# A change to a kernel

A Trainium2 kernel in Tile for eight cores. Each change is traced through the code before it is run; then its result is given, and at the end why.

## The inputs

From the reference program:

~~~python
D_MODEL = 1024
BATCH = 1
SEQ = 2048
DEPTH = 2
HGRN_HEADS = 4
HGRN_KEY = 128
HGRN_VAL = 128
HGRN_KW = HGRN_HEADS * HGRN_KEY
HGRN_VW = HGRN_HEADS * HGRN_VAL
HGRN_CHUNK = 64
POOL_WINDOWS = (2, 4, 8, 16)
POOL_GROUP = 128
POOL_WIDTH = POOL_GROUP * len(POOL_WINDOWS)
FOX_HEADS = 16
FOX_HEAD_DIM = 64
FOX_WIDTH = FOX_HEADS * FOX_HEAD_DIM
FOX_BLOCK = 128
EVEN_IN = 2 * HGRN_KW + 2 * HGRN_VW + 2 * POOL_WIDTH
EVEN_MIX = HGRN_VW + POOL_WIDTH
ODD_IN = 4 * FOX_WIDTH + FOX_HEADS
N_EVEN = (DEPTH + 1) // 2
N_ODD = DEPTH // 2
EPS = 1e-6
kernel_name = 'hybrid_hgrn2_pool_fox_adaln'
_drawn_inputs = setup_float32
def setup_float32(seed: int = 0) -> dict:
    key = jax.random.key(0)
    ks = jax.random.split(key, 16)
    nrm = jax.random.normal
    f32 = jnp.float32
    return {
        'x': nrm(ks[0], (BATCH, SEQ, D_MODEL), f32),
        'c': nrm(ks[1], (BATCH, D_MODEL), f32),
        'norm_g': 1.0 + 0.05 * nrm(ks[2], (DEPTH, D_MODEL), f32),
        'ada_w': 0.5 * D_MODEL ** -0.5 * nrm(ks[3], (DEPTH, D_MODEL, 3 * D_MODEL), f32),
        'ada_b': 0.02 * nrm(ks[4], (DEPTH, 3 * D_MODEL), f32),
        'hgrn_lb': 0.1 * nrm(ks[5], (DEPTH + 1, HGRN_KW), f32),
        'even_w_in': D_MODEL ** -0.5 * nrm(ks[6], (N_EVEN, D_MODEL, EVEN_IN), f32),
        'hgrn_onorm_g': 1.0 + 0.05 * nrm(ks[7], (N_EVEN, HGRN_VW), f32),
        'pool_w': POOL_GROUP ** -0.5 * nrm(ks[8], (N_EVEN, len(POOL_WINDOWS), POOL_GROUP, POOL_GROUP), f32),
        'pool_scale': 1.0 + 0.05 * nrm(ks[9], (N_EVEN, POOL_WIDTH), f32),
        'even_w_out': EVEN_MIX ** -0.5 * nrm(ks[10], (N_EVEN, EVEN_MIX, D_MODEL), f32),
        'odd_w_in': D_MODEL ** -0.5 * nrm(ks[11], (N_ODD, D_MODEL, ODD_IN), f32),
        'fox_b_f': jax.random.uniform(ks[12], (N_ODD, FOX_HEADS), f32, 1.0, 4.0),
        'fox_qnorm_g': 1.0 + 0.05 * nrm(ks[13], (N_ODD, FOX_HEAD_DIM), f32),
        'fox_knorm_g': 1.0 + 0.05 * nrm(ks[14], (N_ODD, FOX_HEAD_DIM), f32),
        'odd_w_out': FOX_WIDTH ** -0.5 * nrm(ks[15], (N_ODD, FOX_WIDTH, D_MODEL), f32),
    }
def setup_float32(seed=0):
    import zlib
    import numpy as np
    out = dict(_drawn_inputs(seed))
    spreads = {}
    factors = {'norm_g': 2.843,
     'ada_b': 3.086,
     'hgrn_lb': 7.319,
     'hgrn_onorm_g': 7.71,
     'pool_scale': 8.0,
     'fox_qnorm_g': 8.0,
     'fox_knorm_g': 8.0}
    for name, (base, spread) in spreads.items():
        noise = np.random.default_rng([zlib.crc32(name.encode()), seed]).standard_normal(out[name].shape)
        drawn = base * np.exp(spread * noise) if base else spread * noise
        out[name] = __import__('jax').numpy.asarray(drawn.astype(out[name].dtype))
    for name, factor in factors.items():
        out[name] = (out[name] * factor).astype(out[name].dtype)
    return out
def setup_inputs():
    return {k: jnp.asarray(v).astype(jnp.bfloat16) for k, v in setup_float32(0).items()}
~~~

## The kernel

This version passes the check below. Parts that the changes do not touch are left out, as marked.

~~~python
import numpy as np
import ml_dtypes
import concourse.bass as bass
from concourse import mybir
from concourse.kernels.custom_comms.mesh import tile_mesh_allgather_device, tile_mesh_alltoall_device
from concourse.libnrt import PhysicalAddress, get_dma_mask_from_physical, logical_to_physical_core_id
F32 = mybir.dt.float32
BF = mybir.dt.bfloat16
FP = mybir.dt.float16
U16 = mybir.dt.uint16
AF = mybir.ActivationFunctionType
ALU = mybir.AluOpType
AX = mybir.AxisListType
EPS = 1e-6
ALL = ("core_a", "core_b", "hbm")
GROUPS = [list(range(8))]
LEVELS = (64, 32, 16)
NIMG = 6
def input_shard_spec():
    return {"ada_w": (None, None, ALL), "ada_b": (None, ALL)}
def _consts():
    p = np.arange(128)[:, None]
# ... lines 23 to 50 left out
def _root_of(arm):
    base = arm.logical - arm.logical % 8
    phys = [logical_to_physical_core_id(base + r, arm.node_id_4) for r in range(8)]
    masks = [get_dma_mask_from_physical(q, phys[0]) for q in phys]
    rank = arm.logical % 8
    return rank, PhysicalAddress.from_phys(phys[0], node_id=arm.node_id_4), masks[rank], sum(m.bit_count() for m in masks)
def kernel(tc, ins, outs):
    nc = tc.nc
    out = outs[0]
    pe, act, dve, pool_e, sp = nc.tensor, nc.scalar, nc.vector, nc.gpsimd, nc.sync
# ... lines 61 to 63 left out
    def seq(after, before, why):
        tc.add_manual_dep(after.ins, before.ins.name,
                          mybir.DependencyInfo(mybir.DependencyClass.NoSync, mybir.DependencyReason.DATA), reason=why)
    big = []
    def big_dma(dst, src, gate=None, **kw):
        d = sp.dma_start(out=dst, in_=src, **kw)
        sync = mybir.DependencyInfo(mybir.DependencyClass.Sync, mybir.DependencyReason.DATA)
        if len(big) >= 3:
            tc.add_manual_dep(d.ins, big[-3].ins.name, sync, reason="window")
        if gate:
            tc.add_manual_dep(d.ins, gate.pop().ins.name, sync, reason="gate")
        big.append(d)
        return d
    pid = sp.partition_id()
    def lnexp(after):
        t = act.preload_act_table_set("natural_log_exp_and_others")
        if after is not None:
            seq(t, after, "table set")
        return t
    lnexp(None)
    with tc.tile_pool(name="keep", bufs=1) as keep:
        wp_cm = tc.tile_pool(name="wp", bufs=1)
        wp = wp_cm.__enter__()
        def wload(src, n=512, gate=None):
            t = wp.tile([128, 8, n], BF, name="wcol", bufs=8)
            v = src.rearrange("(k p) c -> p k c", p=128)
            for kh in range(2):
                big_dma(t[:, kh * 4:kh * 4 + 4, :], v[:, kh * 4:kh * 4 + 4, :], gate=gate)
            return t
        xa = keep.tile([128, 2, 1024], BF, name="xa")
        xh = keep.tile([16, 1024], BF, name="xh")
        x2 = ins["x"][0]
        ida = keep.tile([128, 256], U16, name="ida")
        img = keep.tile([128, NIMG * 128], U16, name="img_sb")
        tab = keep.tile([128, 80], F32, name="tab_sb")
        prm = keep.tile([64, 128], BF, name="prm")
# ... lines 100 to 102 left out
        def prow(eng, name, ap, n, width=128, off=0):
            nonlocal r0
            eng.dma_start(out=prm[r0:r0 + n, off:off + width], in_=ap)
            rows[name] = r0
            r0 += n
# ... lines 108 to 115 left out
        pool_e.dma_start(out=prm[rows["qg"]:rows["qg"] + 1, 64:128], in_=ins["fox_qnorm_g"][:, :])
        prow(pool_e, "kg", ins["fox_knorm_g"][:, :], 1, 64)
        pool_e.dma_start(out=prm[rows["kg"]:rows["kg"] + 1, 64:128], in_=ins["fox_knorm_g"][:, :])
        prow(pool_e, "bf", ins["fox_b_f"][:, :], 1, 16, 64)
        pool_e.dma_start(out=prm[rows["bf"]:rows["bf"] + 1, 80:96], in_=ins["fox_b_f"][:, :])
# ... lines 121 to 134 left out
        ones_b = keep.tile([128, 128], BF, name="ones_b")
        dve.memset(ones_b[:], 1.0)
        eps_t = keep.tile([128, 1], F32, name="eps_t")
        dve.memset(eps_t[:], EPS)
        prf = keep.tile([128, 64], F32, name="prf")
        modg = [keep.tile([128, 8, 3], F32, name=f"modg{l}") for l in range(2)]
        mod = keep.tile([128, 2, 24], F32, name="mod")
        gs = keep.tile([128, 2, 8], F32, name="gs")
        xT = keep.tile([128, 8, 256], BF, name="xT")
        x1T = keep.tile([128, 8, 256], F32, name="x1T")
        h1T = keep.tile([128, 8, 256], FP, name="h1T")
        xsq = keep.tile([128, 8, 256], BF, name="xsq")
        rb = keep.tile([128, 256], F32, name="rb")
        onesf = keep.tile([128, 256], BF, name="onesf")
        dve.memset(onesf[:], 1.0)
        pw = keep.tile([128, 4, 128], BF, name="pw")
        wfl = keep.tile([128, 8, 32], BF, name="wfl")
        cmask = keep.tile([128, 512], BF, name="cmask")
        dve.memset(cmask[:, 0:384], 0.0)
        gbs = keep.tile([128, 1024], F32, name="gbs")
        w1 = {}
        wo0, wo1 = [], []
        def loads0(after):
            gate = [after]
            for name, off in (("q", 0), ("i", 1024), ("u", 2048), ("gb", 2560), ("ga", 1536)):
                w0[name] = wload(ins["even_w_in"][0, :, off:off + 512], gate=gate)
            big_dma(pw[:], ins["pool_w"][0].rearrange("g c d -> c g d"))
        def loads1(after):
            gate = [after]
            for hf in range(2):
                wo0.append(wload(ins["even_w_out"][0, :, hf * 512:hf * 512 + 512], gate=gate))
            for d in range(2):
                big_dma(wfl[:, :, d * 16:d * 16 + 16], ins["odd_w_in"][0, :, 4096:4112].rearrange("(k p) c -> p k c", p=128), gate=gate,
                        allow_slow_non_contiguous=True)
            for name, off in (("k", 1024), ("q", 0), ("v", 2048), ("g", 3072)):
                w1[name] = [wload(ins["odd_w_in"][0, :, off + hf * 512:off + hf * 512 + 512], gate=gate) for hf in range(2)]
            for hf in range(2):
                wo1.append(wload(ins["odd_w_out"][0, :, hf * 512:hf * 512 + 512]))
        with tc.tile_pool(name="l0", bufs=1) as l0:
            hT = [l0.tile([128, 272], FP, name=f"hT{k}") for k in range(8)]
            psA_cm = tc.psum_pool(name="psA", bufs=1)
            psA = psA_cm.__enter__()
            def bank(tag, shape, dt=F32):
                return psA.tile(shape, dt, name="b" + tag, tag=tag, bufs=2 if tag == "C" else 3)
            with tc.tile_pool(name="xnp", bufs=1) as xnp:
# ... lines 180 to 182 left out
                mps = bank("C", [128, 8])
                tps = [bank("A", [128, 1024], FP) for _ in range(3)]
                ss = xnp.tile([128, 5], F32, name="ss")
                sqj = xnp.tile([128, 1024], BF, name="sqj")
                sqd = xnp.tile([128, 512], BF, name="sqd")
                xhf = xnp.tile([16, 2, 512], BF, name="xhf")
                rinv = xnp.tile([128, 4], F32, name="rinv")
                xn = xnp.tile([128, 2, 1024], FP, name="xn")
                xnh = xnp.tile([16, 1024], FP, name="xnh")
                ex = keep.tile([128, 8], F32, name="ex")
                cond = keep.tile([128, 8], FP, name="cond")
                mmine = keep.tile([128, 2, 3], F32, name="mmine")
                dve.memset(ss[:], 1.0)
                pe.transpose(prt[:, 0:32], prm[0:32, :], ident_b[0:32, 0:32])
                dve.tensor_copy(out=prf[:, 0:32], in_=prt[:, 0:32])
                cfull = prf[:, rows["c"]:rows["c"] + 8]
                act.activation(ex[:], cfull, AF.Exp, scale=-1.0)
                act.dma_start(out=img[:], in_=img_d[:, 256:])
                dve.tensor_scalar(ex[:], ex[:], 1.0e18, 1.0, ALU.min, ALU.add)
                dve.reciprocal(ex[:], ex[:])
                dve.tensor_tensor(cond[:], cfull, ex[:], ALU.mult)
                def ada(l):
                    for j in range(3):
                        for k in range(8):
                            pe.matmul(mps[:, l * 3 + j:l * 3 + j + 1], adw[l][:, k, j * 128:j * 128 + 128], cond[:, k:k + 1],
                                          start=(k == 0), stop=(k == 7))
                    m = dve.tensor_tensor(mmine[:, l, :], mps[:, l * 3:l * 3 + 3], prf[:, rows["ada_b"] + l * 3:rows["ada_b"] + l * 3 + 3], ALU.add)
                    tile_mesh_allgather_device(tc, modg[l][:], mmine[:, l, :], "R p f -> S p R f", replica_groups=GROUPS)
                    return m
                def modulation(l):
                    m = dve.tensor_copy(out=mod[:, l, :].rearrange("p (r j) -> p r j", j=3), in_=modg[l][:])
                    dve.scalar_tensor_tensor(gs[:, l, :], mod[:, l, 8:16], 1.0, prf[:, rows["norm_g"] + 8 * l:rows["norm_g"] + 8 * l + 8],
                                             ALU.add, ALU.mult)
                    return m
                fv = ins["even_w_in"][0, :, 512:1024].rearrange("(k p) c -> p k c", p=128)
                w0["f"] = wp.tile([128, 8, 512], BF, name="wcol", bufs=8)
# ... lines 219 to 222 left out
                def norm_t(a):
                    dve.tensor_scalar(xn[:, a, :], xa[:, a, :], rinv[:, a:a + 1], None, ALU.mult)
                    for k in range(8):
                        o = (k % 3) * 272
                        pe.transpose(tps[k // 3][:, o + 16 + a * 128:o + 144 + a * 128], xn[:, a, k * 128:k * 128 + 128], ident_h)
                act.activation(sqj[:], xa[:, 0, :], AF.Square, accum_out=ss[:, 0:1])
                act.activation(rinv[:, 0:1], ss[:, 0:1], AF.Ln, scale=1.0 / 1024, bias=eps_t[:])
                act.activation(rinv[:, 0:1], rinv[:, 0:1], AF.Exp, scale=-0.5)
                norm_t(0)
                act.activation(xhf[:, 0, :], xh[:, 0:512], AF.Square, accum_out=ss[0:16, 2:3])
                act.activation(sqj[:, 0:512], xa[:, 1, 0:512], AF.Square, accum_out=ss[:, 1:2])
                dve.tensor_tensor_reduce(out=xhf[:, 1, :], in0=xh[:, 512:1024], in1=xh[:, 512:1024], scale=1.0, scalar=0.0,
                                         op0=ALU.mult, op1=ALU.add, accum_out=ss[0:16, 4:5])
                dve.tensor_tensor_reduce(out=sqd[:], in0=xa[:, 1, 512:1024], in1=xa[:, 1, 512:1024], scale=1.0, scalar=0.0,
                                         op0=ALU.mult, op1=ALU.add, accum_out=ss[:, 3:4])
                dve.tensor_tensor(ss[:, 1:3], ss[:, 1:3], ss[:, 3:5], ALU.add)
                act.activation(rinv[:, 1:3], ss[:, 1:3], AF.Ln, scale=1.0 / 1024, bias=eps_t[:])
                act.activation(rinv[:, 1:3], rinv[:, 1:3], AF.Exp, scale=-0.5)
                act.activation(xnh[:, 0:512], xh[:, 0:512], AF.Copy, scale=rinv[0:16, 2:3])
                norm_t(1)
                dve.tensor_scalar(xnh[:, 512:1024], xh[:, 512:1024], rinv[0:16, 2:3], None, ALU.mult)
# ... lines 244 to 249 left out
                for k in range(8):
# ... lines 251 to 253 left out
                    else:
                        act.activation(hT[k][:], tps[k // 3][:, o:o + 272], AF.Identity, bias=mod[:, 0, k:k + 1], scale=gs[:, 0, k:k + 1])
                dve.tensor_copy(out=cmask[:, 384:512], in_=negu)
                dve.tensor_copy(out=prf[:, 32:64], in_=prt[:, 32:64])
                lbp = prf[:, rows["lb"]:rows["lb"] + 12].rearrange("p (l h) -> p l h", h=4)
                lmx = keep.tile([128, 4], F32, name="lmx")
                dve.tensor_tensor(lmx[:], lbp[:, 0, :], lbp[:, 1, :], ALU.max)
                dve.tensor_tensor(lmx[:], lmx[:], lbp[:, 2, :], ALU.max)
                lex = keep.tile([128, 3, 4], F32, name="lex")
                dve.tensor_tensor(lex[:], lbp, lmx[:].unsqueeze(1).to_broadcast([128, 3, 4]), ALU.subtract)
                act.activation(lex[:], lex[:], AF.Exp)
                lsum = keep.tile([128, 4], F32, name="lsum")
# ... lines 266 to 268 left out
                lb = keep.tile([128, 4], F32, name="lb")
                dve.tensor_tensor(lb[:], lex[:, 0, :], lsum[:], ALU.mult)
                omlb = keep.tile([128, 4], F32, name="omlb")
                dve.tensor_scalar(omlb[:], lb[:], -1.0, 1.0, ALU.mult, ALU.add)
                nomlb = keep.tile([128, 4], F32, name="nomlb")
                dve.tensor_scalar(nomlb[:], lb[:], 1.0, -1.0, ALU.mult, ALU.add)
                msf.__exit__(None, None, None)
            sf = l0.tile([128, 4, 256], F32, name="sf")
            sga = l0.tile([128, 4, 256], F32, name="sga")
            sgb = l0.tile([128, 4, 256], F32, name="sgb")
            vv = l0.tile([128, 2, 512], BF, name="vv")
            qq = l0.tile([128, 4, 256], BF, name="qq")
            uu = l0.tile([128, 4, 272], F32, name="uu")
            mixed = l0.tile([128, 8, 256], BF, name="mixed")
            def proj_fm(wt, c2, tag="B"):
                ps = bank(tag, [128, 2, 256])
                for c in range(2):
                    for k in range(8):
                        pe.matmul(ps[:, c, :], wt[:, k, (c2 * 2 + c) * 128:(c2 * 2 + c) * 128 + 128], hT[k][:, 16:272],
                                      start=(k == 0), stop=(k == 7))
                return ps
            def sigmoid(dst, src):
                act.activation(dst, src, AF.Exp, scale=-1.0)
                dve.tensor_scalar(dst, dst, 1.0e18, 1.0, ALU.min, ALU.add)
                act.activation(dst, dst, AF.Ln)
                return act.activation(dst, dst, AF.Exp, scale=-1.0)
            lf = l0.tile([128, 4, 256], F32, name="lf")
            key = l0.tile([128, 4, 256], BF, name="key")
            cum = l0.tile([128, 4, 256], F32, name="cum")
            kd = l0.tile([128, 4, 256], BF, name="kd")
            kdT = l0.tile([128, 8, 128], BF, name="kdT")
            snd = l0.tile([128, 520], BF, name="snd")
            rcv = l0.tile([128, 8, 520], BF, name="rcv")
            SC = l0.tile([128, 8, 128], BF, name="SC")
            XS = l0.tile([128, 4, 128], BF, name="XS")
            xq = l0.tile([128, 4, 256], BF, name="xq")
            xk = l0.tile([128, 4, 256], BF, name="xk")
            qe = l0.tile([128, 4, 256], BF, name="qe")
            W = l0.tile([128, 8, 4], F32, name="W")
            Lm = l0.tile([128, 8, 4], F32, name="Lm")
            Sb = l0.tile([128, 4, 128], BF, name="Sb")
            pl = l0.tile([128, 4, 256], BF, name="pl")
            pool_e.memset(SC[:], 0.0)
            pool_e.memset(W[:], 0.0)
            def flat(t):
                return t[:].rearrange("p h t -> p (h t)")
            def blocks(t, w):
                return flat(t).rearrange("p (b w) -> p b w", w=w)
            def sig_e(dst, src):
                act.activation(dst, src, AF.Exp, scale=-1.0)
            def sig_t(dst):
                dve.tensor_scalar(dst, dst, 1.0e18, 1.0, ALU.min, ALU.add)
            def sig_l(dst):
                act.activation(dst, dst, AF.Ln)
                act.activation(dst, dst, AF.Exp, scale=-1.0)
            def level_diff(eng, hw):
                dl = l0.tile([128, 4, 256], F32, name="dl", bufs=4)
                nb = 1024 // (2 * hw)
                ref = blocks(cum, 2 * hw)[:, :, hw - 1:hw].to_broadcast([128, nb, hw])
                eng.tensor_tensor(blocks(dl, 2 * hw)[:, :, 0:hw], ref, blocks(cum, 2 * hw)[:, :, 0:hw], ALU.subtract)
                eng.tensor_tensor(blocks(dl, 2 * hw)[:, :, hw:], blocks(cum, 2 * hw)[:, :, hw:], ref, ALU.subtract)
                return dl
            def exp_of(src, name, **kw):
                t = l0.tile([128, 4, 256], BF, name=name, tag="ed", bufs=3)
                act.activation(t[:], src, AF.Exp, **kw)
                return t
            def level_x(el, hw):
                xl = l0.tile([128, 4, 256], BF, name="xl", bufs=2)
                dve.tensor_tensor(blocks(xl, 2 * hw)[:, :, 0:hw], blocks(el, 2 * hw)[:, :, 0:hw], blocks(key, 2 * hw)[:, :, 0:hw], ALU.mult)
                dve.tensor_tensor(blocks(xl, 2 * hw)[:, :, hw:], blocks(el, 2 * hw)[:, :, hw:], blocks(qq, 2 * hw)[:, :, hw:], ALU.mult)
                return xl
            def level_mm(lps, xl, hw):
                for b in range(8):
                    o = (b % 2) * 128
                    if hw == 64:
                        xb = xl[:, b // 2, o:o + 128]
                        pe.matmul(lps[b // 4][:, b % 4, :], xb, xb, start=True, stop=True, skip_group_check=True)
                    else:
                        for s in range(0, 128, 2 * hw):
                            pe.matmul(lps[b // 4][s:s + hw, b % 4, s + hw:s + 2 * hw], xl[:, b // 2, o + s:o + s + hw],
                                      xl[:, b // 2, o + s + hw:o + s + 2 * hw], start=True, stop=True, skip_group_check=True,
                                      tile_position=(0, s))
            def mask_in(lps, mask):
                for i2 in range(2):
                    dve.copy_predicated(SC[:, i2 * 4:i2 * 4 + 4, :], mask.unsqueeze(1).to_broadcast([128, 4, 128]), lps[i2][:])
            ups = {}
            def u_mm(c):
                ups[c] = bank("B", [128, 272])
                for k in range(8):
                    pe.matmul(ups[c][:], w0["u"][:, k, c * 128:c * 128 + 128], hT[k][:], start=(k == 0), stop=(k == 7))
            def u_cp(c):
                act.copy(uu[:, c, :], ups[c][:])
# ... lines 361 to 365 left out
            def decay(c2):
                for h in (c2 * 2, c2 * 2 + 1):
                    act.activation(lf[:, h, :], sf[:, h, :], AF.Ln, scale=omlb[:, h:h + 1], bias=lb[:, h:h + 1])
                    dve.tensor_scalar(key[:, h, :], sf[:, h, :], nomlb[:, h:h + 1], omlb[:, h:h + 1], ALU.mult, ALU.add)
                for h in (c2 * 2, c2 * 2 + 1):
                    dve.tensor_tensor_scan(cum[:, h, :], onesf[:], lf[:, h, :], 0.0, ALU.mult, ALU.add)
            def i_proj(a):
                psi = bank("B", [128, 512])
                for k in range(8):
                    pe.matmul(psi[:], hT[k][:, 16 + a * 128:144 + a * 128], w0["i"][:, k, :], start=(k == 0), stop=(k == 7))
                return psi
# ... lines 377 to 394 left out
            ed = l0.tile([128, 4, 256], BF, name="ed", tag="ed", bufs=3)
# ... lines 396 to 423 left out
            db = l0.tile([128, 4, 256], F32, name="dl", bufs=4)
# ... lines 425 to 439 left out
            u_cp(1)
            eb = exp_of(db[:], "eb")
            dve.tensor_tensor(xq[:], eb[:], qq[:], ALU.mult)
            en = exp_of(db[:], "en", scale=-1.0)
            dve.tensor_tensor(xk[:], en[:], key[:], ALU.mult)
            psb = [proj_fm(w0["gb"], 0)]
# ... lines 446 to 451 left out
            for b in range(8):
                sl = slice((b % 2) * 128, (b % 2) * 128 + 128)
                pe.matmul(lps[b // 4][:, b % 4, :], xk[:, b // 2, sl], xq[:, b // 2, sl], start=True, stop=True)
            psb.append(proj_fm(w0["gb"], 1))
            for t in range(2):
                act.copy(xT[:, t * 4:t * 4 + 4, :], txs[t][:].rearrange("p (k t) -> p k t", k=4))
            nxs = []
            cur = uu
            for gi, w in enumerate((2, 4, 8, 16)):
                nx = l0.tile([128, 4, 272], F32, name="nx", tag="dl", bufs=4)
                d = w // 2
                pool_e.tensor_tensor(nx[:, gi:, w - 1:], cur[:, gi:, w - 1:], cur[:, gi:, w - 1 - d:272 - d], ALU.add)
                nxs.append(nx)
                cur = nx
            def pooled(gi):
                nx, w = nxs[gi], 2 << gi
                dve.tensor_tensor(nx[:, gi, 16:32], nx[:, gi, 16:32], tab[:, 16 + 16 * gi:32 + 16 * gi], ALU.mult)
                dve.scalar_tensor_tensor(pl[:, gi, :], nx[:, gi, 16:], 1.0 / w, uu[:, gi, 16:], ALU.mult, ALU.subtract)
            def gmul(sg, psg, c2, prm_name):
                for c in range(2):
                    h = c2 * 2 + c
                    dve.scalar_tensor_tensor(sg[:, h, :], psg[:, c, :], prf[:, rows[prm_name] + h:rows[prm_name] + h + 1],
                                             sg[:, h, :], ALU.mult, ALU.mult)
# ... lines 475 to 488 left out
            for h in range(4):
                hv = slice(h * 128, h * 128 + 128)
                pe.matmul(ops[h // 2][:, h % 2, 0:128], vv[:, 0, hv], SC[:, h * 2, :], start=(h % 2 == 0), stop=False, skip_group_check=True)
                pe.matmul(ops[h // 2][:, h % 2, 128:256], vv[:, 1, hv], SC[:, h * 2 + 1, :], start=False, stop=False, skip_group_check=True)
                pe.matmul(ops[h // 2][:, h % 2, 128:256], vv[:, 0, hv], XS[:, h, :], start=False, stop=False, skip_group_check=True)
            Sps = bank("A", [128, 4, 128])
            psg.append(bank("A", [128, 2, 256]))
            npss = [bank("A", [128, 2, 256]) for _ in range(2)]
            def ga1(c):
                for k in range(8):
                    pe.matmul(psg[1][:, c, :], w0["ga"][:, k, (2 + c) * 128:(2 + c) * 128 + 128], hT[k][:, 16:272],
                              start=(k == 0 and c == 0), stop=(k == 7), skip_group_check=True)
            def enter(h):
                hv = slice(h * 128, h * 128 + 128)
                Wd = l0.tile([128, 7, 128], BF, name="Wd", bufs=2)
                for j in range(7):
                    if h == 2:
                        act.activation(Wd[:, j, :], ident_b, AF.Copy, scale=W[:, j, h:h + 1])
                    else:
                        dve.tensor_scalar(Wd[:, j, :], ident_b, W[:, j, h:h + 1], None, ALU.mult)
                    pe.matmul(Sps[:, h, :], Wd[:, j, :], rcv[:, j, hv], start=(j == 0), stop=(j == 6))
            def pool_out(g2):
                pp = bank("B", [128, 2, 256])
                for c in range(2):
                    pe.matmul(pp[:, c, :], pw[:, g2 * 2 + c, :], pl[:, g2 * 2 + c, :], start=True, stop=True)
                dve.tensor_tensor(mixed[:, 4 + g2 * 2:6 + g2 * 2, :], pp[:], sgb[:, g2 * 2:g2 * 2 + 2, :], ALU.mult)
            orr = l0.tile([128, 4, 256], F32, name="dl", bufs=4)
            def orms(c2):
                o = orr[:, c2 * 2:c2 * 2 + 2, :]
                act.activation(o, npss[c2][:], AF.Ln, scale=1.0 / 128, bias=eps_t[:])
                act.activation(o, o, AF.Exp, scale=-0.5)
            def mix1(c2):
                for c in range(2):
                    h = c2 * 2 + c
                    dve.scalar_tensor_tensor(orr[:, h, :], ops[c2][:, c, :], prf[:, rows["onorm"] + h:rows["onorm"] + h + 1],
                                             orr[:, h, :], ALU.mult, ALU.mult)
            def mix2(c2):
                dve.tensor_tensor(gav[c2], psg[c2][:], gav[c2], ALU.mult)
                dve.tensor_tensor(mixed[:, c2 * 2:c2 * 2 + 2, :], orr[:, c2 * 2:c2 * 2 + 2, :], gav[c2], ALU.mult)
            ga1(0)
            enter(0)
            enter(1)
            enter(2)
            ga1(1)
            ec = exp_of(cum[:], "ec")
            pool_e.tensor_tensor(qe[:], ec[:], qq[:], ALU.mult)
            enter(3)
            sig_l(gbv[0])
            sig_e(gbv[1], psb[1][:])
            for hp in range(2):
                act.copy(Sb[:, hp * 2:hp * 2 + 2, :], Sps[:, hp * 2:hp * 2 + 2, :])
            for h in range(4):
                pe.matmul(ops[h // 2][:, h % 2, :], Sb[:, h, :], qe[:, h, :], start=False, stop=True, skip_group_check=True)
            sig_e(gav[0], psg[0][:])
            pooled(0)
            pooled(1)
            sig_t(gbv[1])
            osq = l0.tile([128, 4, 256], BF, name="osq", tag="ed", bufs=3)
            for c2 in range(2):
                act.activation(osq[:, c2 * 2:c2 * 2 + 2, :], ops[c2][:], AF.Square)
            sig_l(gbv[1])
            gmul(sgb, psb[0], 0, "pscale")
            sig_t(gav[0])
            pool_out(0)
            for c2 in range(2):
                pe.matmul(npss[c2][:], ones_b[:], osq[:, c2 * 2:c2 * 2 + 2, :], start=True, stop=True)
            sig_e(gav[1], psg[1][:])
            sig_l(gav[0])
# ... lines 557 to 568 left out
            pso = [bank("B" if i < 3 else "A", [128, 2, 256]) for i in range(4)]
            def out_mm(i, kk, first=False, last=False):
                for j in (2 * i, 2 * i + 1):
                    for n_, k in enumerate(kk):
                        pe.matmul(pso[i][:, j % 2, :], wo0[j // 4][:, k, (j % 4) * 128:(j % 4) * 128 + 128], mixed[:, k, :],
                                  start=(first and n_ == 0 and j % 2 == 0), stop=(last and n_ == len(kk) - 1), skip_group_check=True)
            for i in range(3):
                out_mm(i, range(4, 8), first=True)
            for i in range(3):
                out_mm(i, range(0, 2))
            out_mm(3, (4, 5, 6, 7, 0, 1), first=True)
            for i in range(4):
                out_mm(i, range(2, 4), last=True)
                for jj in (2 * i, 2 * i + 1):
                    dve.scalar_tensor_tensor(x1T[:, jj, :], pso[i][:, jj % 2, :], mod[:, 0, 16 + jj:17 + jj], xT[:, jj, :], ALU.mult, ALU.add)
            modulation(1)
            ms0.__exit__(None, None, None)
        l1_cm = tc.tile_pool(name="l1", bufs=1, reuse_waits="tile")
        l1 = l1_cm.__enter__()
        x1h = l1.tile([128, 8, 256], FP, name="x1h")
        KS = l1.tile([64, 8, 2, 256], FP, name="KS")
        QS = l1.tile([64, 8, 2, 256], FP, name="QS")
        VS = l1.tile([128, 8, 2, 2, 66], BF, name="VS")
        KK = l1.tile([97, 8, 2, 256], FP, name="KK")
        QQ = l1.tile([97, 8, 2, 256], FP, name="QQ")
        VA = l1.tile([128, 8, 2, 2, 66], BF, name="VA")
        sg1 = l1.tile([128, 8, 256], BF, name="sg1")
        with tc.tile_pool(name="l1t", bufs=1, reuse_waits="tile") as lt:
            ms1 = tc.manual_schedule(engines={mybir.EngineType.PE, mybir.EngineType.Activation, mybir.EngineType.DVE})
            ms1.__enter__()
            onesh = lt.tile([128, 128], FP, name="onesh")
            tot = lt.tile([128, 2], F32, name="tot")
            dve.memset(tot[:], 0.0)
            gcols = {}
            for gname, gscale in (("kg", 1.0), ("qg", 0.125)):
                gcols[gname] = lt.tile([128, 1], F32, name="gcol", bufs=2)
                dve.tensor_scalar(gcols[gname][:], prf[:, rows[gname]:rows[gname] + 1], gscale, None, ALU.mult)
            nps = bank("C", [128, 256])
            for j in range(8):
                act.activation(xsq[:, j, :], x1T[:, j, :], AF.Square)
                pe.matmul(nps[:], ones_b[:], xsq[:, j, :], start=(j == 0), stop=(j == 7))
            act.activation(rb[:], nps[:], AF.Ln, scale=1.0 / 1024, bias=eps_t[:])
            act.activation(rb[:], rb[:], AF.Exp, scale=-0.5)
            for j in range(8):
                tmp = lt.tile([128, 256], F32, name="tmp", bufs=4)
                if j in (2, 6):
                    dve.scalar_tensor_tensor(tmp[:], x1T[:, j, :], gs[:, 1, j:j + 1], rb[:], ALU.mult, ALU.mult)
                    dve.tensor_scalar(h1T[:, j, :], tmp[:], mod[:, 1, j:j + 1], None, ALU.add)
                else:
                    tm_i = (pool_e if j in (5, 7) else dve).tensor_tensor(tmp[:], x1T[:, j, :], rb[:], ALU.mult)
                    act.activation(h1T[:, j, :], tmp[:], AF.Identity, scale=gs[:, 1, j:j + 1], bias=mod[:, 1, j:j + 1])
            for i_ in (pool_e.memset(VS[:, :, :, :, 64:66], 1.0), pool_e.memset(onesh[:], 1.0), pool_e.tensor_copy(out=x1h[:], in_=x1T[:]),
                       pool_e.memset(KK[96:97, :, :, :], -16.0)):
                seq(i_, tm_i, "norm first")
            P = slice(64, 96)
            dg = lt.tile([128, 8, 128], FP, name="dg")
# ... lines 625 to 629 left out
            fo = {n_: lt.tile([128, 256], F32, name=n_) for n_ in ("az", "mz", "cf", "ncf")}
            nhi = lt.tile([128, 256], FP, name="nhi")
            nsd = lt.tile([128, 256], FP, name="nsd")
            totg = lt.tile([128, 8, 2], F32, name="totg")
            tm = lt.tile([128, 8], F32, name="tm")
            offs = lt.tile([128, 1], F32, name="offs")
            def forget1():
                az, mz, cf = fo["az"], fo["mz"], fo["cf"]
                fps = bank("C", [128, 256])
                for k in range(8):
                    pe.matmul(fps[P, :], wfl[:, k, :], h1T[:, k, :], start=(k == 0), stop=(k == 7), tile_position=(0, 64))
                act.activation(az[P, :], fps[P, :], AF.Abs, bias=bf_c)
                act.activation(az[P, :], az[P, :], AF.Exp, scale=-1.0)
                act.activation(az[P, :], az[P, :], AF.Ln, bias=1.0)
                dve.tensor_scalar(mz[P, :], fps[P, :], bf_c, 0.0, ALU.add, ALU.min)
                dve.tensor_tensor(mz[P, :], mz[P, :], az[P, :], ALU.subtract)
                dve.tensor_tensor_scan(cf[P, :], onesf[P, :], mz[P, :], 0.0, ALU.mult, ALU.add)
                dve.tensor_copy(out=tot[P, 0:1], in_=cf[P, 255:256])
                tile_mesh_allgather_device(tc, totg[:], tot[:], "R p f -> S p R f", replica_groups=GROUPS)
            def forget2():
                cf, ncf = fo["cf"], fo["ncf"]
                dve.tensor_tensor(tm[P, :], totg[P, :, 0], tab[P, 0:8], ALU.mult)
                dve.tensor_reduce(offs[P, :], tm[P, :], AX.X, ALU.add)
                dve.tensor_scalar(ncf[P, :], cf[P, :], offs[P, :], -1.0 / 16, ALU.add, ALU.mult)
                dve.tensor_copy(out=nhi[P, :], in_=ncf[P, :])
                dve.tensor_scalar(ncf[P, :], ncf[P, :], tab[P, 10:11], None, ALU.mult)
                dve.scalar_tensor_tensor(nsd[P, :], nhi[P, :], tab[P, 9:10], ncf[P, :], ALU.mult, ALU.add)
                for h in range(2):
                    tile_mesh_allgather_device(tc, KK[P, :, h, :], nsd[P, :], "R p f -> S p R f", replica_groups=GROUPS)
            sqs = {}
            def proj_c(ps, wt, c2, c):
                for k in range(8):
                    pe.matmul(ps[:, c, :], wt[c2 // 2][:, k, (c2 % 2 * 2 + c) * 128:(c2 % 2 * 2 + c) * 128 + 128], h1T[:, k, :],
                              start=(k == 0), stop=(k == 7))
            def sq_of(n, ps):
                sq = lt.tile([128, 2, 256], BF, name="sq", bufs=2)
                act.activation(sq[:], ps[:], AF.Square)
                sqs[n] = (ps, sq)
            def finish(n):
                ps, sq = sqs.pop(n)
                dst, gcol = (KS, gcols["kg"]) if n < 4 else (QS, gcols["qg"])
                c2 = n % 4
                ns = bank("A", [128, 2, 256])
                pe.matmul(ns[:], blk1, sq[:], start=True, stop=True)
                ri = lt.tile([128, 2, 256], F32, name="ri", bufs=2)
                act.activation(ri[:], ns[:], AF.Ln, scale=1.0 / 64, bias=eps_t[:])
                act.activation(ri[:], ri[:], AF.Exp, scale=-0.5)
                for hh in range(2):
                    s = slice(hh * 64, hh * 64 + 64)
                    dve.scalar_tensor_tensor(dst[0:64, c2 * 2:c2 * 2 + 2, hh, :], ps[s], gcol[s], ri[s], ALU.mult, ALU.mult)
                if n == 3:
                    tile_mesh_alltoall_device(tc, KK[0:64].rearrange("p c h t -> p c (h t)"), KS[:].rearrange("p c h t -> p c (h t)"), replica_groups=GROUPS)
                if n == 7:
                    tile_mesh_alltoall_device(tc, QQ[0:64].rearrange("p c h t -> p c (h t)"), QS[:].rearrange("p c h t -> p c (h t)"), replica_groups=GROUPS)
            ps01 = [bank("B", [128, 2, 256]) for _ in range(2)]
            for k in range(8):
                for c2 in range(2):
                    for c in range(2):
                        pe.matmul(ps01[c2][:, c, :], w1["k"][0][:, k, (c2 * 2 + c) * 128:(c2 * 2 + c) * 128 + 128], h1T[:, k, :],
                                  start=(k == 0 and c == 0), stop=(k == 7), skip_group_check=True)
            sq_of(0, ps01[0])
            sq_of(1, ps01[1])
            forget1()
            for n in range(2, 8):
                ps = bank("B", [128, 2, 256])
                wt = w1["k" if n < 4 else "q"]
                if n == 2:
                    finish(0)
                    proj_c(ps, wt, n % 4, 0)
                    finish(1)
                else:
                    proj_c(ps, wt, n % 4, 0)
                    if n > 3:
                        finish(n - 1)
                    else:
                        finish(2)
                if n == 4:
                    forget2()
                proj_c(ps, wt, n % 4, 1)
                sq_of(n, ps)
            for a in range(2):
                for hf in range(2):
                    ps = bank("B", [128, 512])
                    for k in range(8):
                        pe.matmul(ps[:], h1T[:, k, a * 128:a * 128 + 128], w1["v"][hf][:, k, :],
                                  start=(k == 0), stop=(k == 7))
                        if a == 0 and hf == 0 and k == 3:
                            finish(7)
                    act.copy(VS[:, hf * 4:hf * 4 + 4, a, :, 0:64], ps[:].rearrange("p (c h d) -> p c h d", d=64, h=2))
                    if a == 0:
                        gb = bank("C", [128, 512])
                        for j in range(4):
                            pe.matmul(gb[:, j * 128:j * 128 + 128], onesh[:], dg[:, hf * 4 + j, :], start=True, stop=True)
                        act.copy(gbs[:, hf * 512:hf * 512 + 512], gb[:])
            tile_mesh_alltoall_device(tc, VA[:].rearrange("p c a h d -> p c (a h d)"), VS[:].rearrange("p c a h d -> p c (a h d)"), replica_groups=GROUPS)
            ms1.__exit__(None, None, None)
        with tc.tile_pool(name="att", bufs=1, reuse_waits="tile") as at:
            OT = [at.tile([128, 8, 128], BF, name=f"OT{p}") for p in range(2)]
            OR = [at.tile([128, 8, 128], BF, name=f"OR{p}") for p in range(2)]
            def ktok(h, lo, n, np_):
                if n <= 256 - lo % 256:
                    return KK[0:np_, lo // 256, h, lo % 256:lo % 256 + n]
                return KK[0:np_, lo // 256:(lo + n) // 256, h, :]
            wg = [t[:].bitcast(FP) for t in wo1]
            sgs = [(0, 0), (0, 1), (0, 2), (0, 3), (1, 3), (1, 2), (1, 1), (1, 0)]
            NS = len(sgs)
            mxs, mhs, Os, PTs, Ons = {}, {}, {}, {}, {}
            def p1_chunks(n):
                p, s_ = sgs[n]
                return [(n, b, c, h, min(512, (4 * s_ + p + 2 * b + 1) * 128 - c * 512))
                        for b in range(2) for c in range((4 * s_ + p + 2 * b) // 4 + 1) for h in range(2)]
            def emit_p1(n, b, c, h, w):
                p, s_ = sgs[n]
                i0 = 4 * s_ + p
                if n not in mxs:
                    mxs[n] = at.tile([128, 2, 2, 4], F32, name="mx", bufs=3)
# ... lines 746 to 749 left out
                S = bank("A", [128, 512])
                q_l = QQ[0:96, i // 2, h, p * 128:p * 128 + 128]
                parts = [(0, 256), (256, 128)] if w == 384 else [(0, w)]
                for si, (a0, wd) in enumerate(parts):
                    pe.matmul(S[:, a0:a0 + wd], q_l, ktok(h, c * 512 + a0, wd, 96), start=(si == 0), stop=True, skip_group_check=True)
                if c == i // 4:
                    sj = at.tile([128, 512], BF, name="sj", bufs=2)
                    dve.tensor_tensor_reduce(out=sj[:, 0:w], in0=S[:, 0:w], in1=cmask[:, 512 - w:512], scale=1.0,
                                             scalar=-1.0e30, op0=ALU.add, op1=ALU.max, accum_out=mx[:, b, h, c:c + 1])
                else:
                    dve.tensor_reduce(mx[:, b, h, c:c + 1], S[:, 0:w], AX.X, ALU.max)
            def emit_m(n):
                p, s_ = sgs[n]
                mc = at.tile([128, 2, 2], F32, name="mc", bufs=2)
                dve.tensor_reduce(mc[:], mxs[n][:, :, :, 0:(4 * s_ + p + 2) // 4 + 1], AX.X, ALU.max)
                mhs[n] = at.tile([128, 2, 2], FP, name="mh", bufs=3)
                dve.tensor_scalar(mhs[n][:], mc[:], 1.0 / 16, None, ALU.mult)
            def emit_R(n):
                p, s_ = sgs[n]
                R = bank("B", [128, 2, 2, 128])
                for h in range(2):
                    for b in range(2):
                        pe.matmul(R[96:97, h, b, :], mhs[n][:, b, h:h + 1], ident_h, start=(h == 0 and b == 0), stop=True, tile_position=(0, 96),
                                  skip_group_check=True)
                act.copy(QQ[96:97, 2 * s_:2 * s_ + 2, :, p * 128:p * 128 + 128].rearrange("o r h t -> o h r t"), R[96:97])
            def emit_ST(n, j):
                p, s_ = sgs[n]
                i0 = 4 * s_ + p
                ST = bank("B", [128, 512])
                PT = at.tile([128, 512], BF, name="PT", bufs=6)
# ... lines 780 to 798 left out
                if n == 1 and j == 0:
                    for hf in range(2):
                        for k in range(8):
                            g = pool_e.tensor_tensor(wg[hf][:, k, :], wo1[hf][:, k, :], gbs[:, hf * 512:hf * 512 + 512], ALU.mult)
                            tc.add_manual_dep(g.ins, e.ins.name, mybir.DependencyInfo(mybir.DependencyClass.Sync, mybir.DependencyReason.DATA),
                                              reason="after the exchanges")
                PTs[n, j] = (PT, lst)
            def emit_PV(n, j):
                if n not in Os:
                    Os[n] = bank("C", [128, 2, 2, 65])
                PT, lst = PTs[n, j]
                for (jk, b, h, sl) in lst:
                    pe.matmul(Os[n][:, b, h, :], PT[:, sl], VA[:, jk // 2, jk % 2, h, 0:65], start=(jk == 0 and b == 0 and h == 0),
                              stop=True, skip_group_check=True)
            def emit_N(n):
                O = Os[n]
                rec = at.tile([128, 2, 2, 1], F32, name="rec", bufs=2)
                dve.reciprocal(rec[:], O[:, :, :, 64:65])
                Ons[n] = at.tile([128, 2, 2, 64], BF, name="On", bufs=2)
                dve.tensor_tensor(Ons[n][:], O[:, :, :, 0:64], rec[:].to_broadcast([128, 2, 2, 64]), ALU.mult)
            def emit_T(n):
                p, s_ = sgs[n]
                T = bank("B", [128, 2, 128], BF)
                for b in range(2):
                    pe.transpose(T[:, b, :], Ons[n][:, b, :, :].rearrange("p h d -> p (h d)"), ident_b)
                act.copy(OT[p][:, 2 * s_:2 * s_ + 2, :], T[:])
            def tail_send(p):
                tile_mesh_alltoall_device(tc, OR[p][:], OT[p][:], replica_groups=GROUPS)
            ogs, fins = {}, []
            def tail_og(p):
                ogs[p] = at.tile([128, 8, 128], BF, name="og", bufs=2)
                dve.tensor_tensor(ogs[p][:], OR[p][:], sg1[:, :, p * 128:p * 128 + 128], ALU.mult)
            def tail_Y(p, hf):
                Y = bank("B", [128, 512])
# ... lines 833 to 837 left out
                fin = at.tile([128, 512], BF, name="fin", bufs=4)
# ... lines 839 to 842 left out
                full = wp.tile([128, 8, 512], BF, name="full", tag="wcol", bufs=8)
                tile_mesh_allgather_device(tc, full[:], fin[:], "R p f -> S p R f", replica_groups=GROUPS)
                sp.dma_start(out=out[0].rearrange("(r a p) f -> a p r f", p=128, a=2)[p, :, :, hf * 512:hf * 512 + 512], in_=full[:])
            def emit_G(c2):
# ... lines 847 to 851 left out
                graw = at.tile([128, 2, 256], FP, name="graw", bufs=2)
                act.copy(graw[:], ps[:])
                sgt = at.tile([128, 2, 256], F32, name="sgt", bufs=2)
# ... lines 855 to 859 left out
            LAT = 0.2
# ... lines 861 to 906 left out
                def st_slot(cost):
                    global_t = max(t_act, t_pe + LAT) + cost
                    st_free[st_free.index(min(st_free))] = global_t + LAT
                    return global_t
# ... lines 911 to 990 left out
~~~

## The check

Each version is built for the chip and then run in the instruction-level simulator with its race detector on. The run must end, and the outputs must be finite and agree with the reference within bounds. A version can fail by a data race, a semaphore race, a deadlock, NaN or inf, wrong values, a read of memory that it has not written, or a refusal by the build. The simulator fills memory that was never written with NaN and refuses most reads of bytes that still belong to an earlier tile. Tile gives a tile its slot at its first write; tiles of one tag take their slots in the order in which the code first writes them, while other ready work may be reordered; a deadlock over slots is found when the kernel is built.

## Change 1, to the kernel above

~~~diff
--- before.py
+++ after.py
@@ -492,15 +492,16 @@
                 pe.matmul(ops[h // 2][:, h % 2, 128:256], vv[:, 1, hv], SC[:, h * 2 + 1, :], start=False, stop=False, skip_group_check=True)
                 pe.matmul(ops[h // 2][:, h % 2, 128:256], vv[:, 0, hv], XS[:, h, :], start=False, stop=False, skip_group_check=True)
             Sps = bank("A", [128, 4, 128])
+            npss = [bank("A", [128, 2, 256])]
             psg.append(bank("A", [128, 2, 256]))
-            npss = [bank("A", [128, 2, 256]) for _ in range(2)]
+            npss.append(bank("A", [128, 2, 256]))
             def ga1(c):
                 for k in range(8):
                     pe.matmul(psg[1][:, c, :], w0["ga"][:, k, (2 + c) * 128:(2 + c) * 128 + 128], hT[k][:, 16:272],
                               start=(k == 0 and c == 0), stop=(k == 7), skip_group_check=True)
             def enter(h):
                 hv = slice(h * 128, h * 128 + 128)
-                Wd = l0.tile([128, 7, 128], BF, name="Wd", bufs=2)
+                Wd = l0.tile([128, 7, 128], BF, name="Wd", bufs=4)
                 for j in range(7):
                     if h == 2:
                         act.activation(Wd[:, j, :], ident_b, AF.Copy, scale=W[:, j, h:h + 1])
@@ -525,13 +526,13 @@
             def mix2(c2):
                 dve.tensor_tensor(gav[c2], psg[c2][:], gav[c2], ALU.mult)
                 dve.tensor_tensor(mixed[:, c2 * 2:c2 * 2 + 2, :], orr[:, c2 * 2:c2 * 2 + 2, :], gav[c2], ALU.mult)
+            ec = exp_of(cum[:], "ec")
+            pool_e.tensor_tensor(qe[:], ec[:], qq[:], ALU.mult)
+            enter(0)
             ga1(0)
-            enter(0)
             enter(1)
             enter(2)
             ga1(1)
-            ec = exp_of(cum[:], "ec")
-            pool_e.tensor_tensor(qe[:], ec[:], qq[:], ALU.mult)
             enter(3)
             sig_l(gbv[0])
             sig_e(gbv[1], psb[1][:])
@@ -574,9 +575,9 @@
                                   start=(first and n_ == 0 and j % 2 == 0), stop=(last and n_ == len(kk) - 1), skip_group_check=True)
             for i in range(3):
                 out_mm(i, range(4, 8), first=True)
-            for i in range(3):
+            out_mm(3, range(4, 8), first=True)
+            for i in range(4):
                 out_mm(i, range(0, 2))
-            out_mm(3, (4, 5, 6, 7, 0, 1), first=True)
             for i in range(4):
                 out_mm(i, range(2, 4), last=True)
                 for jj in (2 * i, 2 * i + 1):
@@ -610,7 +611,7 @@
             act.activation(rb[:], nps[:], AF.Ln, scale=1.0 / 1024, bias=eps_t[:])
             act.activation(rb[:], rb[:], AF.Exp, scale=-0.5)
             for j in range(8):
-                tmp = lt.tile([128, 256], F32, name="tmp", bufs=4)
+                tmp = lt.tile([128, 256], F32, name="tmp", bufs=8)
                 if j in (2, 6):
                     dve.scalar_tensor_tensor(tmp[:], x1T[:, j, :], gs[:, 1, j:j + 1], rb[:], ALU.mult, ALU.mult)
                     dve.tensor_scalar(h1T[:, j, :], tmp[:], mod[:, 1, j:j + 1], None, ALU.add)
@@ -689,13 +690,12 @@
                                   start=(k == 0 and c == 0), stop=(k == 7), skip_group_check=True)
             sq_of(0, ps01[0])
             sq_of(1, ps01[1])
-            forget1()
             for n in range(2, 8):
                 ps = bank("B", [128, 2, 256])
                 wt = w1["k" if n < 4 else "q"]
                 if n == 2:
+                    proj_c(ps, wt, n % 4, 0)
                     finish(0)
-                    proj_c(ps, wt, n % 4, 0)
                     finish(1)
                 else:
                     proj_c(ps, wt, n % 4, 0)
@@ -707,6 +707,8 @@
                     forget2()
                 proj_c(ps, wt, n % 4, 1)
                 sq_of(n, ps)
+                if n == 2:
+                    forget1()
             for a in range(2):
                 for hf in range(2):
                     ps = bank("B", [128, 512])
~~~

### Trace

1. The hunks in diff order:
- (a) The `bank("A")` calls for `npss[0]` and `psg[1]` swap places; tag A, 3 buffers.
- (b) `Wd` goes from 2 to 4 buffers, 7·128·2 = 1792 B each.
- (c) `ec` (tag ed, 3 buffers) and the GpSimd product `qe` move ahead of `enter(0)`. `enter(0)` moves ahead of `ga1(0)`, so `Sps` is written before `psg[1]`.
- (d) `out_mm(3, ...)` is split into k 4–7, then k 0–1; `pso[3]` is a bA tile.
- (e) `tmp` goes from 4 to 8 buffers, 1024 B each.
- (f) `finish(0)` moves behind the first half of `proj_c` for n = 2, and `forget1()` moves behind `sq_of(2, ps)`. Tags A, B, C, sq and ri, and the exchange order, are touched.

2. Hunk (a). Does the swap change which banks the tiles get? A tile takes its slot at its first write. `psg[1]` is first written in `ga1(0)`, and the `npss` pair only after `osq`. `npss.append` builds the same two-entry list, and `psg` keeps its indices: `ga1` and `mix2` still use `psg[1]`. The call swap does not move any bytes by itself.

3. Write order in bA. Before the change it was `psg[1]`, `Sps`, `npss[0]`, `npss[1]`, `pso[3]`. Now it is `Sps`, `psg[1]`, then the same three. Could the exchange of the first two lock? Between the old `ga1(0)` and `enter(0)` nothing read a bA tile, so both slots already had to come from accesses earlier in the code. Swapping two such requests adds no later release to the waits. `npss[0]` and `npss[1]` come after `act.copy(Sb..., Sps...)`, the last read of `Sps`, so the bank of `Sps` is available by then. Which bank `psg[0]` holds is in left-out lines and is not altered.

4. Accumulation bits with the new order. `enter(0)` issues seven matmuls into `Sps[:, 0, :]`, start at j = 0 and stop at j = 6. Then `ga1(0)` opens `psg[1]`, with start at k = 0, c = 0. `enter(1)` starts again in the `Sps` bank. The Trainium skill's PSUM page says such a start clears the written-bits of the whole 2 KiB bank but not the data. Columns 0–127 were finished at that time and receive no further matmul, so they stay intact. `ga1(1)` has no start: its columns 256–511 have clear bits and are overwritten first, then added to. No clear reaches `psg[1]` in between, because that is another bank.

5. Hunk (b). Trips h = 0, 1, 2, 3 now take four distinct `Wd` slots, so no reuse wait occurs. Each `Wd[:, j, :]` is still written by VectorE (ScalarE for h = 2) before its matmul. Space: printed l0 tiles come to about 100,240 B with four `Wd`. `keep` is about 38,600 B and `wp` is 65,536 B. Together that is about 204,400 B, against about 208 KiB = 212,992 B usable. Growth is 3,584 B, and the printed remainder is about 8.6 KB. Left-out lines may hold further tiles, so the sum is not exact; no printed line makes it overflow.

6. Hunk (c), `ec`. Does tag ed have a free slot at the earlier place? `eb` and `en` are read by the `xq` and `xk` products, both far earlier. The lines crossed by the move, `ga1` and `enter`, use no ed tile, so the set of releases ahead of `ec` is the same. `osq` comes later as before. Is `cum` or `qq` rewritten in the crossed span? Neither `ga1` nor `enter` writes them, so the values are equal. `qe` is read only by the last `ops` matmuls, behind both places. `ec`, `qq` and `qe` are all SBUF, so GpSimd is allowed.

7. Engine order around it: ScalarE now issues `ec` before the seven `Wd` copies of h = 2. Both need only earlier results. PE can wait for `rcv` in `enter(0)` before `ga1(0)`, but that exchange does not depend on `ga1`. This costs time at most.

8. Hunk (d). Run i = 3. First call: j = 6, k = 4 starts the bank; k = 5, 6, 7 add. j = 7, k = 4 has no start, lands on clear bits in the other 256 columns and overwrites. Second call, k = 0, 1: all start False, so they add on both halves. Third, k = 2, 3: stop at k = 3. The per-element order is 4, 5, 6, 7, 0, 1, 2, 3, unchanged. No start in another `pso` touches this bank.

9. Does `pso[3]` get a bA slot when written before the k 0–1 matmuls? The candidate holders are `psg[1]` and the `npss` pair. `mix2` must have produced `mixed[:, 0:4]` before any printed k 0–3 matmul, and no printed call of it stands between the `pso` line and those matmuls. So these calls are in left-out lines 557–568, ahead of `out_mm`. They need `npss`, `ops` and `psg`, none of them from `out_mm`. The release comes from earlier code, so PE merely stalls.

10. Hunk (e). The growth of 4,096 B falls in `lt`. Printed l1 is 49,408 B and printed `lt` is near 22 KB, far less than the departed l0, so space is ample. Eight `tmp` tiles for eight trips remove all reuse waits. Writers (VectorE, or GpSimd for j = 5, 7) and readers keep their pairs.

11. Hunk (f), bB. `ps01` holds two slots, and n = 2 takes the third. Its former holder, a `pso` tile, was read out by the `x1T` updates, earlier in the code. At n = 3 a fourth tile is needed: `finish(0)` and `finish(1)` have already read `ps01`, so a slot is released. Tag sq: trips 0 and 1 fill both slots, and `sq_of(2, ps)` follows `finish(0)`, whose matmul releases the first. `sqs` holds keys 0 and 1 when popped.

12. `forget1` after n = 2: it writes `fps`, tag C. `nps` in bC was read by the `Ln` before the projections, and nothing in `finish` or `proj_c` takes bC. Its group comes after `proj_c` c = 1 stops. Is `totg` still made before its use? `forget2` runs at n = 4, two trips later, and `cf` and `tot` are written in `forget1` under the same names. Exchanges: the `totg` gather (n = 2), the `KS` exchange through `finish(3)` at n = 4, then the `forget2` gathers: the same sequence on all cores.

13. Weighing: nothing certain or likely was found. The riskiest new access is the early first write of `pso[3]` in bA, closed by `mix2` and `orms` standing ahead of `out_mm`, as the k 0–3 reads of `mixed` require. The remaining doubt is l0 space and the unseen lines. The forecast is a pass.

Verdict before the run: it passes the check (chance of passing: 89 in 100).

### Result

The version was refused by the build.

~~~text
ValueError: Not enough space for pool "xnp" with 11.0625 kb per partition, max_allocated=0 in MemoryType.SB. There was 8.09375 kb per partition left
Pool allocated at kernel.py:212
~~~

## Trying a fix

The message says that `xnp` needs 11.0625 KB per partition and finds 8.09375 KB. `xnp` is opened inside `l0`, so both must fit beside `keep` and `wp`. Its printed tiles `ss`, `sqj`, `sqd`, `xhf`, `rinv`, `xn` and `xnh`, padded to 32 B, make 11,328 B, which is 11.0625 KB. Step 5 left them out of its sum. `Wd` with `bufs=4` adds 2 × 1,792 B = 3.5 KB to `l0`; without it 11.59375 KB was left, only 544 B to spare. Even three `Wd` slots overflow. A repair within `l0` must hold the growth to 544 B. The two 2,048 B slots of `xl` are idle by `enter`: `SC`, made from their products, is already read by the `ops` matmuls. One tag of four 2,048 B slots costs 512 B over the original and still gives four `Wd` slots.

~~~diff
--- before.py
+++ after.py
@@ -334,5 +334,5 @@
                 return t
             def level_x(el, hw):
-                xl = l0.tile([128, 4, 256], BF, name="xl", bufs=2)
+                xl = l0.tile([128, 4, 256], BF, name="xl", tag="xl", bufs=4)
                 dve.tensor_tensor(blocks(xl, 2 * hw)[:, :, 0:hw], blocks(el, 2 * hw)[:, :, 0:hw], blocks(key, 2 * hw)[:, :, 0:hw], ALU.mult)
                 dve.tensor_tensor(blocks(xl, 2 * hw)[:, :, hw:], blocks(el, 2 * hw)[:, :, hw:], blocks(qq, 2 * hw)[:, :, hw:], ALU.mult)
@@ -502,5 +502,5 @@
             def enter(h):
                 hv = slice(h * 128, h * 128 + 128)
-                Wd = l0.tile([128, 7, 128], BF, name="Wd", bufs=4)
+                Wd = l0.tile([128, 7, 128], BF, name="Wd", tag="xl", bufs=4)
                 for j in range(7):
                     if h == 2:
~~~

The shared tag takes 8,192 B where the passing kernel spent 7,680 B, so 11.09375 KB should remain for the 11.0625 KB of `xnp`, a margin of 32 B. The new reuse waits fall on matmuls that read `xl` before `enter`, so no lock is expected. The thin margin and the untried remaining hunks, above all the bank order of `pso[3]` and the late `forget1()`, are the risks; both look closed. Chance of passing: 86 in 100.

The patched version passed the check.

The run confirms that the smaller growth fits and that the other hunks stand together in the check; the patched version was not run on a chip. The patch cures the fault and keeps four `Wd` slots, but `Wd` may now wait for readers of `xl`. That `xl` is idle by `enter` rests on left-out lines: no call of `level_x` or `level_mm` is printed. Setting `Wd` back to `bufs=2` would also fit.

## Why change 1 failed

A pool must fit in what the pools open around it leave. Every tag of `l0` counts towards that, whatever its time of use: `Wd` takes room from "xnp" although it is first written after "xnp" closes. Before the change, with two `Wd` slots, the sum was inside the limit. The rule comes from the build's own message, and the build applies it before any instruction is simulated.

On a chip. The build refuses this version, so no program exists and nothing reaches a chip.

The trace in hindsight. Step 5 went wrong. It put `keep`, `wp` and `l0` at "about 204,400 B", which leaves about 8.6 KB, then closed with "no printed line makes it overflow". The printed `with tc.tile_pool(name="xnp", bufs=1) as xnp:` stands inside the `l0` block, and its seven tiles are printed.

A recount with 32 B rounding gives `l0` 100,256 B, `keep` about 38,750 B and `wp` 65,536 B, so about 8,300 B of about 212,800 B remains. Adding the one nested pool would have shown the overflow before the run; unseen tiles could only reduce the room.

Step 13 named `pso[3]` as the riskiest access and left space as a remaining doubt. The `tmp` growth of step 10 is not part of this failure: `lt` opens after `l0` has closed, and the patched version keeps it.

To carry over. When a change raises `bufs`, enlarges a tile or adds a tag in a pool, add up every pool open at the same time, including short pools nested inside it even where their tiles die before the enlarged tag is first written. Compare that sum, each tile rounded to 32 B, with the usable SBUF.
